# A change to a kernel

A Trainium2 kernel in raw Bass. Each change is traced through the code before it is run; then its result is given, and at the end why.

## The inputs

From the reference program:

~~~python
D_MODEL = 2048
BATCH = 1
SEQ = 256
DEPTH = 2
MEM_LEN = 256
EPS = 1e-6
GDN_HEADS = 8
GDN_DK = 128
GDN_DV = 128
GDN_CONV = 4
GDN_CHUNK = 64
LRU_WIDTH = D_MODEL // 2
LRU_BLOCKS = 8
LRU_BLOCK = LRU_WIDTH // LRU_BLOCKS
LRU_CONV = 4
LRU_C = 8.0
SWA_HEADS = 32
SWA_KV_HEADS = 8
SWA_GROUP = SWA_HEADS // SWA_KV_HEADS
SWA_HD = 64
SWA_WINDOW = 128
SWA_BLOCK = 128
ROPE_THETA = 10000.0
X_HEADS = 4
X_HD = 128
D_FF = 5632
FFN_CONV = 3
GDN_QK = GDN_HEADS * GDN_DK
GDN_V = GDN_HEADS * GDN_DV
GDN_QKV = 2 * GDN_QK + GDN_V
HYB_SIZES = (GDN_QKV, GDN_V, GDN_HEADS, GDN_HEADS, LRU_WIDTH, LRU_WIDTH)
HYB_IN = GDN_QKV + GDN_V + 2 * GDN_HEADS + 2 * LRU_WIDTH
HYB_MIX = GDN_V + LRU_WIDTH
SWA_Q = SWA_HEADS * SWA_HD
SWA_KV = SWA_KV_HEADS * SWA_HD
SWA_SIZES = (SWA_Q, SWA_KV, SWA_KV)
SWA_IN = SWA_Q + 2 * SWA_KV
X_INNER = X_HEADS * X_HD
N_EVEN = (DEPTH + 1) // 2
N_ODD = DEPTH // 2
kernel_name = 'hybrid_gdn_rglru_swa_trunk'
~~~

The reference program's inputs, by name, type and shape:

~~~text
x: float32 [1, 256, 2048]
mem: float32 [1, 256, 2048]
positions: int32 [1, 256]
norm_mix: float32 [2, 2048]
norm_cross: float32 [2, 2048]
norm_mem: float32 [2, 2048]
norm_ffn: float32 [2, 2048]
xq_w: float32 [2, 2048, 512]
xkv_w: float32 [2, 2048, 1024]
xo_w: float32 [2, 512, 2048]
xq_norm: float32 [2, 128]
xk_norm: float32 [2, 128]
ffn_in_w: float32 [2, 2048, 11264]
ffn_conv_w: float32 [2, 3, 5632]
ffn_conv_b: float32 [2, 5632]
ffn_out_w: float32 [2, 5632, 2048]
hyb_in_w: float32 [1, 2048, 6160]
hyb_out_w: float32 [1, 2048, 2048]
gdn_conv_w: float32 [1, 4, 3072]
gdn_a_log: float32 [1, 8]
gdn_dt_bias: float32 [1, 8]
gdn_norm: float32 [1, 128]
lru_conv_w: float32 [1, 4, 1024]
lru_conv_b: float32 [1, 1024]
lru_wr: float32 [1, 8, 128, 128]
lru_br: float32 [1, 1024]
lru_wi: float32 [1, 8, 128, 128]
lru_bi: float32 [1, 1024]
lru_lambda: float32 [1, 1024]
swa_in_w: float32 [1, 2048, 3072]
swa_out_w: float32 [1, 2048, 2048]
swa_q_norm: float32 [1, 64]
swa_k_norm: float32 [1, 64]
swa_sinks: float32 [1, 32]
~~~

## The kernel

This version passes the check below. Parts that the changes do not touch are left out, as marked.

~~~python
import math
from contextlib import ExitStack
import numpy as np
import concourse.bass as bass
from concourse import mybir
F32 = mybir.dt.float32
F32R = mybir.dt.float32r
I32 = mybir.dt.int32
ALU = mybir.AluOpType
ACT = mybir.ActivationFunctionType
AX = mybir.AxisListType
P = 128
# ... lines 13 to 18 left out
HEADS = 8
# ... lines 20 to 29 left out
F_FF = 5632
FT = F_FF // P
FFN_CHUNKS = (16, 16, 12)
NK = 4
# ... lines 34 to 37 left out
PAIRS = HEADS // 2
# ... lines 39 to 44 left out
XO = [MEM[1] + 16, 0]
FFN = [XO[0] + 8, 0]
FFN_PIECES = sum(2 * (c // 2) * 4 + 8 * (c // 4) for c in FFN_CHUNKS)
SWKV = FFN[0] + FFN_PIECES
# ... lines 49 to 57 left out
S_PHASE = {"x": 0, "mem0": 1, "mix0": 2, "xo0": 3, "ffn0": 4, "mix1": 5, "xo1": 6}
# ... lines 59 to 65 left out
def constants():
# ... lines 67 to 93 left out
    freq = (1.0 / (np.float32(10000.0) ** (np.arange(0, 64, 2, dtype=np.float32) / np.float32(64)))).astype(np.float32)
# ... lines 95 to 120 left out
def trunk(nc, a, out):
    ctx = ExitStack()
    with ctx:
        def sb(name, shape, dt=F32, scope=ctx):
            return scope.enter_context(nc.sbuf_tensor(name, shape, dt))
# ... lines 126 to 145 left out
        def c_(name, n=P):
            return cst[:, CONST[name]:CONST[name] + n]
# ... lines 148 to 193 left out
        with s2:
            xsq = sb("x_sq", [P, 2, 512], scope=s2)
# ... lines 196 to 213 left out
            with s4:
                posi = sb("pos_int", [P, TOK], I32, scope=s4)
                cosb = sb("cos", [P, TOK], scope=s4)
                sinb = sb("sin", [P, TOK], scope=s4)
                ang = sb("angle", [P, 3, TOK], scope=s4)
# ... lines 219 to 238 left out
        SW = ctx.enter_context(nc.psum_tensor("stream", [P, 4, 512], F32))
        BK = ctx.enter_context(nc.psum_tensor("bank", [P, 4, 512], F32))
        ST = [SW[:, i, :] for i in range(2)]
        B = [BK[:, i, :] for i in range(4)] + [SW[:, i, :] for i in (2, 3)]
# ... lines 243 to 259 left out
        pieces_done, group_evac = sem("pieces_done"), sem("group_evac")
        dve_link, act_link = sem("dve_link"), sem("act_link")
# ... lines 262 to 291 left out
        gt_conv, gt_silu, ffn_act, ffn_right = sem("ffn_conv_done"), sem("ffn_silu"), sem("ffn_act"), sem("ffn_cross_copied")
        pos_loaded, ang_ready, trig_ready = sem("pos_loaded"), sem("angles"), sem("trig")
# ... lines 294 to 314 left out
        GROUP = stage_groups()
# ... lines 316 to 329 left out
        def _(sp):
            xv_ = a["x"].rearrange("b (t p) d -> p (b t) d", p=P)
            sp.dma_start(cst[:, 0:2 * P], a["consts"][:, 0:2 * P]).then_inc(ident_loaded, 16)
            def load(n, k, turn, src, rows, c0):
                if not isinstance(n, int) or n >= NRAW:
                    sp.wait_ge(lo_split, n - NRAW + 1)
                sp.dma_start(raw[:, k], src[rows:rows + NK * P, bass.ds(c0, COLS)]
                             .rearrange("(k p) c -> p k c", p=P)).then_inc(w_loaded[k], 16)
            def load_group(n, src, c0, quarters=4):
                for q in range(quarters):
                    if n == HYB:
                        sp.dma_start(x_tok[:, :, 512 * q:512 * q + 512], xv_[:, :, 512 * q:512 * q + 512]).then_inc(x_loaded[q], 16)
                    load(n + q, (n + q) % NRAW, 0, src, q * NK * P, c0)
# ... lines 343 to 346 left out
            for p in range(PAIRS):
# ... lines 348 to 352 left out
            def load_common(layer, mixout):
                for t in range(32):
                    g, q = mix_order(layer, t)
                    load(MIXOUT[layer] + t, t % NRAW, 0, mixout, q * NK * P, g * COLS)
# ... lines 357 to 362 left out
                for c, size, tile, n, g in ffn_parts(layer):
                    with sp.Fori(0, size // 2) as i:
                        for half in range(2):
                            for q in range(4):
                                load(n + 4 * half + q + i * 8, q, 0, a["ffn_in_w"][layer], q * NK * P,
                                     half * F_FF + tile * P + i * COLS)
                    n += 4 * size
                    quarters = size // 4
                    for g in range(8):
                        for q in range(quarters):
                            load(n + g * quarters + q, (g * quarters + q) % NRAW, 0, a["ffn_out_w"][layer],
# ... lines 374 to 376 left out
            for g in range(4):
                load_group(SWKV + 4 * g, a["swa_in_w"][0], SWA_HEADS * SWA_HD + g * COLS)
# ... lines 379 to 384 left out
        def _(pool):
# ... lines 386 to 407 left out
            def load_mem(layer, quarters):
                mv = a["mem"].rearrange("b (t p) d -> p (b t) d", p=P)
                for j in quarters:
# ... lines 411 to 413 left out
            def add_squares(name):
                phase, turn = S_PHASE[name], POOLED.index(name)
                pool.wait_ge(ss_done, ss_total(phase - 1))
                for g in range(1, 7):
                    pool.wait_ge(sq_ready, 8 * phase + g + 1)
                    if g == 1:
                        nc.gpsimd.tensor_tensor(sacc[:], xsq[:, 0], xsq[:, 1], ALU.add).then_inc(sq_added, 1)
                    else:
                        pool.wait_ge(sq_added, 6 * turn + g - 1)
                        nc.gpsimd.tensor_tensor(sacc[:], sacc[:], xsq[:, g % 2], ALU.add).then_inc(sq_added, 1)
            load_mem(0, range(4))
# ... lines 425 to 434 stand in the diff
            link = Link(act, act_link)
            f = nc.scalar.activation
            def two(ap):
                return ap.rearrange("p (k c) -> p k c", k=2)
            def split(n, i=0):
# ... lines 440 to 443 left out
                if n >= NSPLIT:
                    act.wait_ge(pieces_done, n - NSPLIT + 1 + 8 * i)
                nc.scalar.copy(whi[:, k], raw[:, n % NRAW]).then_inc(hi_split, 1)
            loaded = [None]
            def tables(name):
                if loaded[0] != name:
                    nc.scalar.preload_act_table_set(name)
                loaded[0] = name
            LN_EXP, SILU, GELU = "natural_log_exp_and_others", "silu_and_others", "gelu_apprx_tanh_and_others"
            def square(phase, g, src, dst):
# ... lines 454 to 458 left out
                f(dst, src, ACT.Square).then_inc(sq_ready, 1)
            def row_rstd(phase):
                act.wait_ge(ss_done, ss_total(phase))
                tables(LN_EXP)
                link(f(rtmp[:], B[5 if phase == S_PHASE["mem0"] else 0][:, 0:TOK], ACT.Ln, bias=eps_col, scale=1.0 / D))
                f((rstd_m if phase == S_PHASE["mem0"] else rstd)[:], rtmp[:], ACT.Exp, scale=-0.5).then_inc(rstd_guess, 1)
            gains = a["norm_mix"].rearrange("a b -> (a b)").rearrange("(r c) -> r c", c=P)
            act.dma_start(prow[0:2 * KT, 0, :], gains).then_inc(gain_loaded, 16)
            tables(LN_EXP)
# ... lines 468 to 473 left out
            def x_hi(g):
# ... lines 475 to 477 left out
                src = x_bank(g)
                for b in range(2):
                    last = nc.scalar.activation(h[:, 2 * g + b, 0, :], src[:, b * TOK:b * TOK + TOK], ACT.Copy, scale=pcol("norm_mix", 2 * g + b))
                last.then_inc(h_hi, 1)
                nc.scalar.copy(xT[:, 2 * g:2 * g + 2, :], two(src[:])).then_inc(xt_copied, 1)
# ... lines 483 to 499 left out
            def gates(t):
                if t == 5:
                    act.wait_ge(b_loaded, 64)
                    tables(LN_EXP)
# ... lines 504 to 507 left out
                if t == 9:
                    tables(LN_EXP)
# ... lines 510 to 512 left out
            def head_square(ni, g, src, dst):
                act.wait_ge(group_evac, g + 1)
                if ni:
                    act.wait_ge(n_ss, ni)
                f(dst, src, ACT.Square).then_inc(n_sq, 1)
            def head_rstd(ni, bank, dst, width):
# ... lines 519 to 521 left out
                tables(LN_EXP)
                link(f(dst, bank, ACT.Ln, bias=eps_col, scale=1.0 / width))
                f(dst, dst, ACT.Exp, scale=-0.5).then_inc(n_r, 1)
# ... lines 525 to 533 left out
            def gdn_front(p, t):
# ... lines 535 to 570 left out
                if t == 15:
                    act.wait_ge(group_evac, 6 * p + 4)
# ... lines 573 to 587 left out
                if t == 23:
                    act.wait_ge(group_evac, 6 * p + 6)
                    f(gl_, gl_, ACT.Gelu_apprx_tanh).then_inc(gate_out, 1)
            def gdn_tail(p, t):
                if t == 0:
                    act.wait_ge(uw_done, p + 1)
                    if p:
                        act.wait_ge(ws_done, 3 * p)
                    nc.scalar.copy(wsb[:], B[3][:]).then_inc(w_ready, 1)
                    tables(LN_EXP)
                    act.wait_ge(lru_ln, 4 * p + 1)
                    f(rt[:], rt[:], ACT.Exp).then_inc(lru_ln, 1)
                    f(l1, l2[:], ACT.Ln, bias=one_col).then_inc(lru_ln, 1)
                    f(l2[:], l2[:], ACT.Ln, scale=2.0, bias=ldiv[:, 4:5]).then_inc(lru_ln, 1)
                if t == 1:
                    act.wait_ge(lru_dif, p + 1)
                    f(l2[:], l2[:], ACT.Exp, scale=0.5, bias=lnhalf_col).then_inc(lru_root, 1)
                if t == 7:
                    act.wait_ge(os_done, 4 * p + 4)
                    f(osq, B[5][:], ACT.Square).then_inc(o_sq, 1)
                if t == 8:
                    act.wait_ge(o_ss, p + 1)
                    tables(LN_EXP)
                    link(f(ro[:], B[4][:], ACT.Ln, bias=eps_col, scale=1.0 / DK))
                    f(ro[:], ro[:], ACT.Exp, scale=-0.5).then_inc(o_r, 1)
            def mem_quarter(layer, j):
                if layer == 0:
                    for g in (2 * j, 2 * j + 1):
# ... lines 616 to 618 left out
                        square(S_PHASE["mem0"], g, B[g % 2][:], msq[g % 2])
            def mem_side(layer, t):
                n0, s, r = ((qb, kb, vbuf) if layer == 0 else (nraw, nsq, nr))
                g = t // 4
                if t in (3, 7):
                    head_square(N_MEM[layer] + g, GROUP[MEM[layer]] + g, n0[:], s[:])
# ... lines 625 to 630 left out
            for p in range(PAIRS):
                for t in range(PAIR_TICKS):
# ... lines 633 to 635 left out
                    if p:
                        gdn_tail(p - 1, t)
                    else:
                        gates(t)
                    if p == PAIRS - 1 and t >= 21:
                        mem_quarter(0, t - 21)
            def residual(phase, start, g, ticks):
                act.wait_ge(group_evac, GROUP[start] + g + 1)
                square(phase, g, xT[:, 2 * g:2 * g + 2, :], xsq[:, g % 2])
            def cross(layer):
# ... lines 646 to 656 left out
                def scale(j):
# ... lines 658 to 660 left out
                    tables(LN_EXP)
# ... lines 662 to 664 left out
            def common(layer):
                def mixout(t, cast=True):
# ... lines 667 to 669 left out
                    if q == 3:
                        residual(S_PHASE[f"mix{layer}"], MIXOUT[layer], g, 4)
# ... lines 672 to 674 left out
                        mixout(t - 32, t != 34)
                        swa_side(t)
                    first = 9
                for t in range(first, 32):
# ... lines 679 to 689 stand in the diff
                        scale(0)
                    if layer and t == 5:
                        exps(0)
                        exps(1)
# ... lines 694 to 715 left out
                for g in range(8):
# ... lines 717 to 719 left out
                    residual(S_PHASE[f"xo{layer}"], XO[layer], g, 1)
                row_rstd(S_PHASE[f"xo{layer}"])
                tables(SILU)
                for c, size, tile, n, g0 in ffn_parts(layer):
                    done = (tile // 2) + layer * (FT // 2)
                    with act.Fori(0, size // 2) as i:
                        for t in range(8):
                            split(n + t + AHEAD, i)
                            if t in (3, 7):
                                act.wait_ge(pieces_done, n + t + 1 + 8 * i)
                                nc.scalar.copy(two(frt[:, t // 4]), wide(g0 + t // 4)[:, :, TOK:512]).then_inc(ffn_right, 1)
# ... lines 731 to 734 left out
                    g0 += size
                    q = size // 4
                    for g in range(8):
                        for t in range(q):
                            split(n + g * q + t + AHEAD)
# ... lines 740 to 745 stand in the diff
                act.wait_ge(oT_done, g + 1)
                if g >= 2:
                    act.wait_ge(o_stored[g % 2], 16 * (g // 2))
                nc.scalar.copy(ost[:, g % 2].rearrange("p t (k c) -> p k t c", k=2),
# ... lines 750 to 758 left out
            def swa_side(t):
# ... lines 760 to 768 left out
                if t >= 5 and g < 8 and t == 4 * g + 5:
                    for n in range(2):
# ... lines 771 to 773 left out
                        for i in range(4):
                            k = 4 * n + i
                            src = score_cols(i, n)
                            f(sc[:, i, 0:P] if n == 0 else sc[:, i, P:384], src, ACT.Exp, scale=rq[:, k:k + 1],
# ... lines 778 to 782 left out
                if g < 8 and t == 4 * g + 3:
                    swa_rope(N_ROPE + 2 + g, GROUP[SWQ] + g, 3)
                g = (t - 4) // 4
                if t >= 4 and g < 8 and t == 4 * g + 4:
                    ni = N_ROPE + 2 + g
                    act.wait_ge(n_ss, ni + 1)
                    act.wait_ge(n_out, ni)
                    tables(LN_EXP)
                    link(f(rq_log, B[0][:, 0:8], ACT.Ln, bias=eps_col, scale=1.0 / SWA_HD))
# ... lines 792 to 811 stand in the diff
                if t in (4, 8):
                    swa_rope(N_ROPE + g - 1, 0, 4)
                if t in (8, 12):
                    act.wait_ge(ksw_done, g - 1)
                    nc.scalar.copy(kTs[:, 2 * (g - 2):2 * g - 2, :], B[2][:].rearrange("p (k c) -> p k c", k=2)).then_inc(ksw_ready, 1)
# ... lines 817 to 829 left out
        def _(dve):
# ... lines 831 to 835 left out
                k = n % NSPLIT
                dve.wait_ge(hi_split, n + 1 + 8 * i)
                v.tensor_tensor(wlo[:, k], raw[:, n % NRAW], whi[:, k].bitcast(F32), ALU.subtract).then_inc(lo_split, 1)
            def two(ap):
                return ap.rearrange("p (k c) -> p k c", k=2)
            def evac_scaled(dst, start, gi, n, i=0, rows=rstd):
                dve.wait_ge(pieces_done, n + 1 + 8 * i)
                r = rows[:].unsqueeze(1).to_broadcast([P, 2, TOK])
                v.tensor_tensor(dst, two(ST[gi % 2][:]), r, ALU.mult).then_inc(group_evac, 1)
            def refine(r, u, total, width):
                link(v.scalar_tensor_tensor(u, total, EPS * width, r, ALU.add, ALU.mult))
                link(v.scalar_tensor_tensor(u, u, -0.5 / width, r, ALU.mult, ALU.mult))
                return v.scalar_tensor_tensor(r, u, 1.5, r, ALU.add, ALU.mult)
            def refine_rows(phase):
                dve.wait_ge(rstd_guess, phase + 1)
                mem = phase == S_PHASE["mem0"]
                refine((rstd_m if mem else rstd)[:], rtmp[:], B[5 if mem else 0][:, 0:TOK], D).then_inc(rstd_ready, 1)
                dve.wait_ge(rstd_ready, phase + 1)
            def split_act(dst, src, done):
                link(v.tensor_copy(act_[:, dst, 0, :], src))
                v.tensor_tensor(act_[:, dst, 1, :], src, act_[:, dst, 0, :].bitcast(F32), ALU.subtract).then_inc(done, 1)
            def split_h(g, src, gain, k):
                for b in range(2):
                    s = src[:, b * TOK:b * TOK + TOK]
                    last = v.tensor_scalar(h[:, 2 * g + b, 0, :], s, pcol(gain, k + 2 * g + b), None, ALU.mult)
                link(last)
                for b in range(2):
                    s = src[:, b * TOK:b * TOK + TOK]
# ... lines 864 to 866 left out
            def conv(pad, dst, name, col, stride, taps, bias=None):
                for b in range(2):
                    if bias is None:
                        last = v.tensor_scalar(dst[:, b * TOK:b * TOK + TOK], pad[:, b, taps - 1:taps - 1 + TOK],
                                               par[:, col(taps - 1, b)], None, ALU.mult)
                    else:
                        last = v.tensor_scalar(dst[:, b * TOK:b * TOK + TOK], pad[:, b, taps - 1:taps - 1 + TOK],
                                               par[:, col(taps - 1, b)], par[:, bias(b)], ALU.mult, ALU.add)
                for j in range(taps - 1):
                    link(last)
                    for b in range(2):
                        d = dst[:, b * TOK:b * TOK + TOK]
                        last = v.scalar_tensor_tensor(d, pad[:, b, j:j + TOK], par[:, col(j, b)], d, ALU.mult, ALU.add)
                return last
            for k, value in enumerate((EPS, math.log(DK ** -0.5), math.log(0.5), 1.0, 1e-18)):
# ... lines 882 to 910 left out
            v.tensor_reduce(x_total, x_ss.rearrange("p (t q) -> p t q", t=TT), AX.X, ALU.add).then_inc(rtok_sum, 1)
# ... lines 912 to 921 left out
            def gates(t):
                if t == 5:
# ... lines 924 to 929 left out
                    link(v.tensor_tensor(c3(lp[:, 2, 0:16]), ba[:, :, 8:16], rowp[:, 1, :].unsqueeze(1).to_broadcast([P, TT, 8]), ALU.add))
# ... lines 931 to 962 left out
            def hyb_front(p, t):
                n = HYB + PAIR_TICKS * p + t
                j, gi = t // 4, 6 * p + t // 4
# ... lines 966 to 1002 left out
                if t in (3, 7, 13):
                    if t == 13:
                        j, gi, n = 2, gi - 1, n - 2
# ... lines 1006 to 1012 left out
                    dve.wait_ge(group_evac, gi + 1)
# ... lines 1014 to 1024 left out
                if t >= 15 and t % 2:
                    dve.wait_ge(tu_done, 5 * p + level)
                    dve.wait_ge(tu_ready, 6 * p + level)
                    if level < 5:
                        v.tensor_tensor(W4[:, 1:3, 0:TOK], W4[:, 1:3, 0:TOK], two(B[3][:]), ALU.subtract).then_inc(tu_ready, 1)
# ... lines 1030 to 1039 left out
                if t == 19:
                    pad = pads[:, gi % 2]
                    dve.wait_ge(group_evac, gi + 1)
# ... lines 1043 to 1103 left out
            def mem_quarter(layer, j):
                dve.wait_ge(pieces_done, (MEM[0] - 4 + j if layer == 0 else XQ[0] + 4 + j) + 1)
                for g in (2 * j, 2 * j + 1):
                    if layer == 0:
                        dve.wait_ge(sq_ready, 8 * S_PHASE["mem0"] + g + 1)
# ... lines 1109 to 1111 left out
            for p in range(PAIRS):
                for t in range(PAIR_TICKS):
# ... lines 1114 to 1129 left out
                    if p == PAIRS - 1 and t >= 21:
                        mem_quarter(0, t - 21)
            def mem_side(layer, t):
                n0, s, r = ((qb, kb, vbuf) if layer == 0 else (nraw, nsq, nr))
                g = t // 4
                if t % 4 == 3:
# ... lines 1136 to 1140 left out
                    evac_scaled(two(n0[:]), MEM[layer], GROUP[MEM[layer]] + g, MEM[layer] + t, rows=rstd_m)
                if t in (4, 8):
                    head_norm(N_MEM[layer] + g - 1, n0, r, s, B[0], xk[layer][:, 2 * (g - 1):2 * g, :], key_gain[:, layer:layer + 1])
            def head_norm(ni, src, r, s, bank, dst, gain):
                dve.wait_ge(n_r, ni + 1)
                link(refine(r[:], s[:], bank[:], X_HD))
                v.scalar_tensor_tensor(dst, two(src[:]), gain, two(r[:]), ALU.mult, ALU.mult).then_inc(n_out, 1)
            def residual(gi, g, n, gain, k, bank=None):
                dve.wait_ge(pieces_done, n + 1)
                x2 = xT[:, 2 * g:2 * g + 2, :]
                v.tensor_tensor(x2, two(ST[gi % 2] if bank is None else bank), x2, ALU.add).then_inc(group_evac, 1)
                if gain:
                    dve.wait_ge(group_evac, gi + 1)
                    split_h(g, x2.rearrange("p k c -> p (k c)"), gain, k)
            def cross(layer):
                def negmax(h):
                    dve.wait_ge(xs_done, 4 * layer + h + 1)
                    link(v.tensor_reduce(xmx[:, h, 0:2], two(x_scores(layer, h)[:]), AX.X, ALU.max))
                    v.tensor_tensor(xmx[:, h, 2:4], xmx[:, h, 0:2], neg_xrq[:, 2 * h:2 * h + 2], ALU.mult).then_inc(xneg, 1)
                def norm(h):
                    dve.wait_ge(xexp, 4 * layer + h + 1)
                    link(v.reciprocal(xmx[:, h, 0:2], xmx[:, h, 4:6]))
                    v.tensor_tensor(two(xp[:, h % 2]), two(xp[:, h % 2]), xmx[:, h, 0:2].unsqueeze(2).to_broadcast([P, 2, TOK]),
# ... lines 1164 to 1175 left out
            def ffn(layer):
# ... lines 1177 to 1179 left out
                for c, size, tile, n, g0 in ffn_parts(layer):
                    cw = PCOL["ffn_conv_w"] + 3 * FT * layer + tile
                    cb = PCOL["ffn_conv_b"] + FT * layer + tile
                    done = (tile // 2) + layer * (FT // 2)
                    with dve.Fori(0, size // 2) as i:
                        link.start(i, 6)
                        for t in range(8):
                            split(n + t + AHEAD, i)
                            if t in (3, 7):
                                dve.wait_ge(ffn_right, 2 * done + t // 4 + 1 + 2 * i)
                                both = wide(g0 + t // 4)
                                v.tensor_tensor(two(frt[:, t // 4]), both[:, :, 0:TOK], two(frt[:, t // 4]), ALU.add).then_inc(group_evac, 1)
                                dve.wait_ge(group_evac, g0 + t // 4 + 1 + 2 * i)
                            if t == 3:
                                link(v.tensor_tensor(gpad[:, 0, :, 2:2 + TOK], two(frt[:, 0]),
                                                     rstd[:].unsqueeze(1).to_broadcast([P, 2, TOK]), ALU.mult))
                                conv(gpad[:, 0], gcv[:, 0], None, lambda k, b: bass.ds(cw + FT * k + b + 2 * i, 1), 0, 3,
                                     bias=lambda b: bass.ds(cb + b + 2 * i, 1)).then_inc(gt_conv, 1)
                            if t == 6:
                                dve.wait_ge(gt_silu, done + 1 + i)
                                link(v.tensor_tensor(two(gcv[:, 0]), two(gcv[:, 0]),
                                                     rstd[:].unsqueeze(1).to_broadcast([P, 2, TOK]), ALU.mult))
                            if t == 7:
                                link(v.tensor_tensor(fup[:], frt[:, 1], gcv[:, 0], ALU.mult))
                                split_act(bass.ds(2 * i, 2), two(fup[:]), ffn_act)
                        link.end(size // 2)
                    n += 4 * size
                    g0 += size
                    q = size // 4
                    for g in range(8):
# ... lines 1210 to 1212 left out
                        dve.wait_ge(pieces_done, n + g * q + q)
                        x2, both = xT[:, 2 * g:2 * g + 2, :], wide(g0 + g)
                        link(v.tensor_tensor(x2, both[:, :, TOK:512], x2, ALU.add))
                        v.tensor_tensor(x2, both[:, :, 0:TOK], x2, ALU.add).then_inc(group_evac, 1)
# ... lines 1217 to 1222 stand in the diff
                    g, q = mix_order(layer, t)
                    if q == 3:
                        residual(GROUP[MIXOUT[layer]] + g, g, MIXOUT[layer] + t, "norm_cross", KT * layer,
                                 B[1] if layer and g == 2 else None)
# ... lines 1227 to 1237 left out
                for t in range(8):
                    split(XQ[layer] + t + AHEAD)
                    if t == 1:
                        refine_rows(S_PHASE[f"mix{layer}"])
                    if t in (3, 7):
                        evac_scaled(xq[:, t // 4 * 2:t // 4 * 2 + 2, :], 0, GROUP[XQ[layer]] + t // 4, XQ[layer] + t)
# ... lines 1244 to 1279 left out
                for g in range(8):
                    split(XO[layer] + g + AHEAD)
                    residual(GROUP[XO[layer]] + g, g, XO[layer] + g, "norm_ffn", KT * layer)
                refine_rows(S_PHASE[f"xo{layer}"])
                ffn(layer)
            def rope(t, ni, gi, n, dst, gain, sem_out):
                r = ni - N_ROPE
                if t == 3:
# ... lines 1288 to 1293 left out
                    evac_scaled(two(nraw[:]), 0, gi, n)
                if t == 5:
                    dve.wait_ge(n_r, ni + 1)
                    link(refine(nr[:], nsq[:], B[0][:], SWA_HD))
                    v.scalar_tensor_tensor(two(nraw[:]), two(nraw[:]), pcol(gain, 0), two(nr[:]), ALU.mult, ALU.mult).then_inc(n_out, 1)
                if t == 7:
                    dve.wait_ge(rot_done, r + 1)
                    dve.wait_ge(trig_ready, 2)
                    v.tensor_tensor(two(nsq[:]), two(B[1][:]), sinb[:].unsqueeze(1).to_broadcast([P, 2, TOK]), ALU.mult)
                    link(v.tensor_tensor(two(nraw[:]), two(nraw[:]), cosb[:].unsqueeze(1).to_broadcast([P, 2, TOK]), ALU.mult))
                    v.tensor_tensor(dst, two(nraw[:]), two(nsq[:]), ALU.add).then_inc(sem_out, 1)
            by_half = lambda ap: ap.rearrange("p (k b) -> p b k", b=2)
            def shift(g, n):
# ... lines 1307 to 1309 left out
                v.tensor_tensor(sst[:, 3, h4], sst[:, 1, h4], sinks[:, 4 * g:4 * g + 4], ALU.add).then_inc(s_neg, 1)
            def softmax_in(g):
# ... lines 1312 to 1314 left out
                link(v.tensor_reduce(sst[:, 0, 6:8], two(B[4][:]), AX.X, ALU.max))
                shift(g, 1)
            def softmax_out(g, n):
# ... lines 1318 to 1320 left out
                link(v.tensor_tensor(sst[:, 5, h4], sst[:, 2, h4], sst[:, 4, h4], ALU.add))
# ... lines 1322 to 1328 left out
            def swa_side(t):
# ... lines 1330 to 1333 left out
                if g < 8 and t == 4 * g + 3:
                    rope(3, N_ROPE + 2 + g, GROUP[SWQ] + g, SWQ + t, None, None, None)
                g = (t - 4) // 4
                if t >= 4 and g < 8 and t == 4 * g + 4:
# ... lines 1338 to 1341 left out
                    v.tensor_tensor(two(nr[:]), two(B[1][:]), sinb[:].unsqueeze(1).to_broadcast([P, 2, TOK]), ALU.mult)
                    link(v.tensor_tensor(two(nraw[:]), two(nraw[:]), q_cos.unsqueeze(1).to_broadcast([P, 2, TOK]), ALU.mult))
                    v.tensor_tensor(two(qf[:]), two(nraw[:]), two(nr[:]), ALU.add).then_inc(q_rot, 1)
# ... lines 1345 to 1353 left out
                if t >= 11 and t == 4 * g + 11:
                    dve.wait_ge(pv_done, g + 1)
                    split_act(slice(2 * g, 2 * g + 2), two(B[5][:]), swa_out)
            for t in range(16):
                split(MEM[0] + t + AHEAD)
                if t == 1:
                    refine_rows(S_PHASE["mem0"])
                hyb_tail(PAIRS - 1, t)
                if t == 0:
# ... lines 1363 to 1387 stand in the diff
                if t in (7, 11):
                    rope(7, N_ROPE + g - 1, 0, 0, kTt[:, 2 * (g - 1):2 * g, :], "swa_k_norm", kT_done)
                if g < 2 and k == 3:
                    rope(3, N_ROPE + g, GROUP[SWKV] + g, SWKV + t, None, "swa_k_norm", kT_done)
                if t == 13:
                    dve.wait_ge(trig_ready, 2)
                    gain = pcol("swa_q_norm", 0)
                    v.tensor_scalar(q_cos, cosb[:], gain, SWA_HD ** -0.5, ALU.mult, ALU.mult)
                    v.tensor_scalar(q_rotm, c_("rot"), gain, SWA_HD ** -0.5, ALU.mult, ALU.mult)
                    v.tensor_copy(ident_r, ident)
                    for k in range(2):
                        v.tensor_copy(band_r[:, k * P:k * P + P], c_("band", 256)[:, P:256])
                    v.tensor_copy(band_r[:, TOK:512], c_("band", 256))
                    v.tensor_scalar(neg_sinks, sinks[:], -1.0, None, ALU.mult).then_inc(q_tables, 1)
                    dve.wait_ge(q_tables, 1)
                if t in (11, 15):
# ... lines 1404 to 1406 left out
                    evac_scaled(two(nraw[:]), 0, GROUP[SWKV] + g, SWKV + t)
# ... lines 1408 to 1413 left out
        def _(pe):
            mm = nc.tensor.matmul
            def two(ap):
                return ap.rearrange("p (k c) -> p k c", k=2)
            def transpose(o, i):
                return nc.tensor.transpose(o, i, ident)
            def piece(n, gi, q, last_q, src, kts, bank=None):
                k = n % NSPLIT
                pe.wait_ge(lo_split, n + 1)
                if q == 0 and gi >= 2 and bank is not B[1]:
                    pe.wait_ge(group_evac, gi - 1)
                if bank is None:
                    bank = ST[gi % 2]
                for m in range(2):
                    for kk, kt in enumerate(kts):
                        o = bank[:, m * TOK:m * TOK + TOK]
                        w = slice(m * P, m * P + P)
                        first = q == 0 and m == 0 and kk == 0
                        final = q == last_q and kk == len(kts) - 1
                        mm(o, whi[:, k, kk, w], src[:, kt, 0, :], start=first, stop=False, skip_group_check=True)
                        mm(o, whi[:, k, kk, w], src[:, kt, 1, :], start=False, stop=False, skip_group_check=True)
                        last = mm(o, wlo[:, k, kk, w], src[:, kt, 0, :], start=False, stop=final, skip_group_check=True)
                last.then_inc(pieces_done, 1)
            def wide_piece(n, gi, q, kts, i, src=h, last_q=3):
                k = n % NSPLIT
                pe.wait_ge(lo_split, n + 1 + 8 * i)
                if q == 0:
                    pe.wait_ge(group_evac, gi - 1 + 2 * i)
                bank = wide(gi)
                for m in range(2):
                    for kk, kt in enumerate(kts):
                        w = slice(m * P, m * P + P)
                        mm(bank[:, m, :], whi[:, k, kk, w], src[:, kt, :, :], start=(q == 0 and kk == 0), stop=False, skip_group_check=True)
                        last = mm(bank[:, m, 0:TOK], wlo[:, k, kk, w], src[:, kt, 0, :], start=False,
                                  stop=(q == last_q and kk == len(kts) - 1), skip_group_check=True)
                last.then_inc(pieces_done, 1)
            def tick(start, t, src, quarters=4, ready=None):
                g, q = t // quarters, t % quarters
                if ready:
                    ready(q)
                piece(start + t, GROUP[start] + g, q, quarters - 1, src, range(NK * q, NK * q + NK))
            def h_is(phase):
                return lambda q: pe.wait_ge(h_ready, 8 * H_PHASE[phase] + 2 * q + 2)
            def sum_squares(name, g, sq, bank):
                phase = S_PHASE[name]
                if name in POOLED:
                    if g == 6:
                        pe.wait_ge(rstd_ready, phase)
                        pe.wait_ge(sq_added, 6 * POOLED.index(name) + 6)
                        for b in range(2):
                            mm(bank[:, 0:TOK], ones, sacc[:, b * TOK:b * TOK + TOK], start=(b == 0), stop=False, skip_group_check=True)
                    if g == 7:
                        pe.wait_ge(sq_ready, 8 * phase + 8)
                        for b in range(2):
                            last = mm(bank[:, 0:TOK], ones, sq[:, 1, b * TOK:b * TOK + TOK], start=False, stop=(b == 1), skip_group_check=True)
                        last.then_inc(ss_done, 1)
                    return
                pe.wait_ge(sq_ready, 8 * phase + g + 1)
                if g == 0 and phase:
                    pe.wait_ge(rstd_ready, phase)
                for b in range(2):
                    last = mm(bank[:, 0:TOK], ones, (sq[g % 2] if isinstance(sq, list) else sq[:, g % 2])[:, b * TOK:b * TOK + TOK], start=(g == 0 and b == 0),
                              stop=(g == 7 and b == 1), skip_group_check=True)
                last.then_inc(ss_done, 1)
# ... lines 1478 to 1498 left out
            def gates(t):
# ... lines 1500 to 1520 left out
                if t == 9:
                    pe.wait_ge(g_ready, 1)
                    pe.wait_ge(c_loaded, 16)
                    mm(B[4][:, 256:272], c_("tri"), gg, start=True, stop=True)
                    mm(B[4][:, 272:288], c_("chunk"), gg, start=True, stop=True).then_inc(gc_done, 1)
            def units(bank, lhs, rhs):
                for u in range(4):
                    s = slice(u * P, u * P + P)
                    last = mm(bank[:, s], lhs[:, s], rhs if rhs.shape[1] == P else rhs[:, s], start=True, stop=True)
                return last
            def chunks(bank, o, lhs, rhs):
                for u in range(4):
                    for c in range(2):
                        rows, s = slice(CHUNK * c, CHUNK * c + CHUNK), slice(u * CHUNK, u * CHUNK + CHUNK)
                        last = mm(bank[rows, o + u * CHUNK:o + u * CHUNK + CHUNK], lhs[rows, s], rhs[rows, s], start=True, stop=True)
                return last
            def chunk_grams(bank, o, lhs, rhs):
                for u in range(4):
                    for c in range(2):
                        rows, s = slice(CHUNK * c, CHUNK * c + CHUNK), slice(u * P + CHUNK * c, u * P + CHUNK * c + CHUNK)
                        last = mm(bank[rows, o + u * CHUNK:o + u * CHUNK + CHUNK], lhs[:, s], rhs[:, s], start=True, stop=True)
                return last
            def chunk_turns(bank, src):
# ... lines 1544 to 1597 left out
            def hyb_tail(p, t):
# ... lines 1599 to 1618 left out
                if t in (1, 3, 5, 7):
# ... lines 1620 to 1624 left out
                    if c == 0 and p == PAIRS - 1:
                        pe.wait_ge(rstd_ready, S_PHASE["mem0"] + 1)
# ... lines 1627 to 1644 left out
            def mem_quarter(layer, j):
# ... lines 1646 to 1648 left out
                elif layer == 0:
                    pe.wait_ge(ri_tanh, PAIRS)
                    pe.wait_ge(gdn_out, PAIRS - 1)
                else:
                    pe.wait_ge(rstd_ready, S_PHASE["mix0"] + 1)
# ... lines 1654 to 1674 left out
            def head_ss(ni, s, bank, w=None):
# ... lines 1676 to 1678 left out
                mm(bank[:], w if w is not None else ones, s[:], start=True, stop=True).then_inc(n_ss, 1)
            def mem_side(layer, t):
# ... lines 1681 to 1684 left out
                if t in (12, 16):
                    pe.wait_ge(group_evac, GROUP[MEM[layer]] + g)
# ... lines 1687 to 1693 left out
            def cross(layer):
                def scores(h):
                    if h in (0, 2):
                        pe.wait_ge(group_evac, GROUP[XQ[layer]] + 1 + h // 2)
# ... lines 1698 to 1728 left out
                def sums(j):
# ... lines 1730 to 1732 left out
                    if layer and j == 0:
                        pe.wait_ge(rstd_ready, S_PHASE["mix1"] + 1)
# ... lines 1735 to 1741 left out
            def xo_heads(g, heads):
                n, gi = XO[1] + g, GROUP[XO[1]] + g
                k = n % NSPLIT
                pe.wait_ge(xo_out, 4 + heads[-1] + 1)
                if heads[0] == 0:
                    pe.wait_ge(lo_split, n + 1)
                    pe.wait_ge(group_evac, gi - 1)
                for m in range(2):
                    for kt in heads:
                        o = ST[gi % 2][:, m * TOK:m * TOK + TOK]
# ... lines 1752 to 1755 left out
                if heads[-1] == 3:
                    last.then_inc(pieces_done, 1)
            def common(layer):
# ... lines 1759 to 1765 left out
                mix, xo = f"mix{layer}", f"xo{layer}"
                def mixout(t):
# ... lines 1768 to 1772 left out
                    piece(MIXOUT[layer] + t, GROUP[MIXOUT[layer]] + g, q, 3, act_, range(NK * q, NK * q + NK), B[1] if third else None)
# ... lines 1774 to 1777 left out
                for t in range(9 * layer, 32):
                    mixout(t)
                    if layer == 0 and t == 0:
                        mem_side(0, 16)
                    g = {10: 0, 11: 1, 12: 2}.get(t) if layer and t <= 12 else t // 4 - 1 if t % 4 == 0 and t else None
# ... lines 1783 to 1793 stand in the diff
                        scores(0)
                        scores(1)
                    if layer and t == 7:
                        turn(0)
                        turn(1)
# ... lines 1799 to 1828 left out
                for g in range(8):
                    if layer and g < 2:
                        xo_heads(g, (2, 3))
                    else:
                        if g == 0:
                            pe.wait_ge(xo_out, 4)
                        piece(XO[layer] + g, GROUP[XO[layer]] + g, 0, 0, act_, range(4))
                    if layer == 0 and g == 0:
                        mem_side(1, 16)
                    if g:
                        if g == 1:
                            pe.wait_ge(n_out, 6 + 12 * layer)
                        sum_squares(xo, g - 1, xsq, B[0])
                sum_squares(xo, 7, xsq, B[0])
                ffn(layer)
            def ffn(layer):
                ph = H_PHASE[f"xo{layer}"]
                for c, size, tile, n, g0 in ffn_parts(layer):
                    done = (tile // 2) + layer * (FT // 2)
                    with pe.Fori(0, size // 2) as i:
                        for half in range(2):
                            for q in range(4):
                                if c == 0:
                                    pe.wait_ge(h_ready, 8 * ph + 2 * q + 2)
                                wide_piece(n + 4 * half + q, g0 + half, q, range(4 * q, 4 * q + 4), i)
                    n += 4 * size
                    g0 += size
                    q_ = size // 4
                    for g in range(8):
# ... lines 1858 to 1870 stand in the diff
                pe.wait_ge(group_evac, g0 + g + 1)
                if g >= 2:
                    pe.wait_ge(o_staged, g - 1)
                for b in range(2):
                    for t in range(TT):
                        o = b * TOK + t * P
                        last = transpose(B[1 + g % 2][:, o:o + P], xT[:, 2 * g + b, t * P:t * P + P])
                last.then_inc(oT_done, 1)
            def rope(t, ni):
                if t == 4:
                    head_ss(ni, nsq, B[0], c_("half"))
                if t == 7:
                    pe.wait_ge(n_out, ni + 1)
                    mm(B[1][:], c_("rot"), nraw[:], start=True, stop=True).then_inc(rot_done, 1)
            def swa_side(t):
                g = (t - 4) // 4
                if t >= 4 and g < 8 and t == 4 * g + 4:
                    ni = N_ROPE + 2 + g
                    pe.wait_ge(group_evac, GROUP[SWQ] + g + 1)
# ... lines 1890 to 1897 left out
                    halves = c_("half")[:, 0:P:64]
# ... lines 1899 to 1912 left out
                if t >= 5 and g < 8 and t == 4 * g + 5:
# ... lines 1914 to 1920 left out
                    mm(two(B[4][:]), ident_r, band_r[:, TOK:512].unsqueeze(1).to_broadcast([P, 2, TOK]), start=True, stop=False,
# ... lines 1922 to 1946 left out
            def swa_v(j):
                pe.wait_ge(group_evac, GROUP[SWKV] + 3 + j)
# ... lines 1949 to 1955 left out
            for t in range(16):
# ... lines 1957 to 1959 left out
                    mem_quarter(0, 3)
                hyb_tail(PAIRS - 1, t)
                if t == 0:
                    mem_sums(3)
                mem_side(0, t)
# ... lines 1965 to 1970 stand in the diff
                    rope(4, N_ROPE + g - 1)
                if t in (7, 11):
                    rope(7, N_ROPE + g - 1)
                if t in (8, 12):
# ... lines 1975 to 1977 left out
                    mm(B[2][:], c_("swap"), kTt[:, 2 * (g - 2):2 * g - 2, :], start=True, stop=True).then_inc(ksw_done, 1)
                if t == 13:
                    swa_v(0)
            for t in range(32):
                tick(SWQ, t, h, ready=h_is("ffn0"))
# ... lines 1983 to 1990 left out
def kernel(**inputs):
# ... lines 1992 to 1994 left out
    arrays = {f"in_{name}": np.ascontiguousarray(inputs[name]) for name in _INS}
# ... lines 1996 to 2002 left out
~~~

## The check

Each version is built for the chip and then run in the instruction-level simulator with its race detector on. The run must end, and the outputs must be finite and agree with the reference within bounds. A version can fail by a data race, a semaphore race, a deadlock, NaN or inf, wrong values, a read of memory that it has not written, or a refusal by the build. The simulator fills memory that was never written with NaN and refuses most reads of bytes that still belong to an earlier tile.

## Change 1, to the kernel above

~~~diff
--- before.py
+++ after.py
@@ -425,10 +425,10 @@
             load_mem(1, range(1))
             add_squares("mix0")
             load_mem(1, range(1, 4))
-            add_squares("ffn0")
-            pool.wait_ge(pieces_done, SWKV)
+            pool.wait_ge(ffn_act, FT // 2)
             pool.dma_start(posi[:], a["positions"].rearrange("b s -> (b s)").partition_broadcast(P)).then_inc(pos_loaded, 16)
             pool.dma_start(sinks[:], a["swa_sinks"].rearrange("a h -> (a h)").partition_broadcast(P)).then_inc(pos_loaded, 16)
+            add_squares("ffn0")
             add_squares("mix1")
         @block.scalar
         def _(act):
@@ -679,11 +679,12 @@
                     mixout(t)
                     if t == 0:
                         mem_side(0, 16)
-                row_rstd(S_PHASE[f"mix{layer}"])
                 ni = N_XQ[layer]
                 exps, copy, scale = cross(layer)
                 for t in range(8):
                     split(XQ[layer] + t + AHEAD)
+                    if t == 0:
+                        row_rstd(S_PHASE[f"mix{layer}"])
                     if t in (3, 7):
                         head_square(ni + t // 4, GROUP[XQ[layer]] + t // 4, xq_flat(t // 4), nsq[:])
                     if t == 4:
@@ -740,6 +741,10 @@
                             if c == 2 and layer == 1 and g and t == 1:
                                 store(g - 1)
                         if c == 2 and layer == 0:
+                            if g == 5:
+                                act.wait_ge(ang_ready, 1)
+                                f(sinb[:], ang[:, 0, :], ACT.Sin).then_inc(trig_ready, 1)
+                                f(cosb[:], ang[:, 1, :], ACT.Sin).then_inc(trig_ready, 1)
                             act.wait_ge(group_evac, g0 + g + 1)
                             square(S_PHASE["ffn0"], g, xT[:, 2 * g:2 * g + 2, :], xsq[:, g % 2])
             def store(g):
@@ -792,20 +797,17 @@
                     f(rq, rq_log, ACT.Exp, scale=-0.5).then_inc(n_r, 1)
             for t in range(16):
                 split(MEM[0] + t + AHEAD)
-                gdn_tail(PAIRS - 1, t)
                 if t == 0:
                     mem_quarter(0, 3)
+                gdn_tail(PAIRS - 1, t)
                 if t == 1:
                     row_rstd(S_PHASE["mem0"])
                 mem_side(0, t)
             common(0)
-            row_rstd(S_PHASE["ffn0"])
-            act.wait_ge(ang_ready, 1)
-            tables(SILU)
-            f(sinb[:], ang[:, 0, :], ACT.Sin).then_inc(trig_ready, 1)
-            f(cosb[:], ang[:, 1, :], ACT.Sin).then_inc(trig_ready, 1)
             for t in range(16):
                 split(SWKV + t + AHEAD)
+                if t == 0:
+                    row_rstd(S_PHASE["ffn0"])
                 g, k = t // 4, t % 4
                 if g < 2 and k == 3:
                     swa_rope(N_ROPE + g, GROUP[SWKV] + g, 3)
@@ -1217,6 +1219,27 @@
                         if norm:
                             dve.wait_ge(group_evac, g0 + g + 1)
                             split_h(g, x2.rearrange("p k c -> p (k c)"), "norm_mix", KT)
+                            angles(g)
+            def angles(g):
+                c1 = 6.28125
+                c2 = float(np.float32(2 * math.pi - c1).view(np.int32) & -4096) and float(
+                    (np.array(np.float32(2 * math.pi - c1)).view(np.int32) & -4096).view(np.float32))
+                c3_ = 2 * math.pi - c1 - c2
+                if g == 1:
+                    dve.wait_ge(pos_loaded, 32)
+                    link(v.tensor_copy(ang[:, 2, :], posi[:]))
+                    link(v.tensor_scalar(ang[:, 0, :], ang[:, 2, :], c_("freq", 1), None, ALU.mult))
+                    link(v.tensor_scalar(ang[:, 1, :], ang[:, 0, :], 1.0 / (2 * math.pi), None, ALU.mult))
+                    link(v.tensor_scalar(ang[:, 1, :], ang[:, 1, :], 12582912.0, None, ALU.add))
+                    link(v.tensor_scalar(ang[:, 1, :], ang[:, 1, :], -12582912.0, None, ALU.add))
+                if g == 2:
+                    for part in (c1, c2, c3_):
+                        link(v.scalar_tensor_tensor(ang[:, 0, :], ang[:, 1, :], -part, ang[:, 0, :], ALU.mult, ALU.add))
+                if g == 3:
+                    link(v.tensor_scalar(ang[:, 0, :], ang[:, 0, :], -3.1415925, 3.1415925, ALU.max, ALU.min))
+                    link(v.tensor_scalar(ang[:, 1, :], ang[:, 0, :], -1.0, None, ALU.mult))
+                    link(v.tensor_tensor(ang[:, 1, :], ang[:, 1, :], ang[:, 0, :], ALU.min))
+                    v.tensor_scalar(ang[:, 1, :], ang[:, 1, :], math.pi / 2, None, ALU.add).then_inc(ang_ready, 1)
             def common(layer):
                 def mixout(t):
                     split(MIXOUT[layer] + t + AHEAD)
@@ -1363,25 +1386,10 @@
                     mem_quarter(0, 3)
                 mem_side(0, t)
             common(0)
-            dve.wait_ge(pos_loaded, 32)
-            link(v.tensor_copy(ang[:, 2, :], posi[:]))
-            link(v.tensor_scalar(ang[:, 0, :], ang[:, 2, :], c_("freq", 1), None, ALU.mult))
-            link(v.tensor_scalar(ang[:, 1, :], ang[:, 0, :], 1.0 / (2 * math.pi), None, ALU.mult))
-            link(v.tensor_scalar(ang[:, 1, :], ang[:, 1, :], 12582912.0, None, ALU.add))
-            link(v.tensor_scalar(ang[:, 1, :], ang[:, 1, :], -12582912.0, None, ALU.add))
-            c1 = 6.28125
-            c2 = float(np.float32(2 * math.pi - c1).view(np.int32) & -4096) and float(
-                (np.array(np.float32(2 * math.pi - c1)).view(np.int32) & -4096).view(np.float32))
-            c3_ = 2 * math.pi - c1 - c2
-            for part in (c1, c2, c3_):
-                link(v.scalar_tensor_tensor(ang[:, 0, :], ang[:, 1, :], -part, ang[:, 0, :], ALU.mult, ALU.add))
-            link(v.tensor_scalar(ang[:, 0, :], ang[:, 0, :], -3.1415925, 3.1415925, ALU.max, ALU.min))
-            link(v.tensor_scalar(ang[:, 1, :], ang[:, 0, :], -1.0, None, ALU.mult))
-            link(v.tensor_tensor(ang[:, 1, :], ang[:, 1, :], ang[:, 0, :], ALU.min))
-            v.tensor_scalar(ang[:, 1, :], ang[:, 1, :], math.pi / 2, None, ALU.add).then_inc(ang_ready, 1)
-            refine_rows(S_PHASE["ffn0"])
             for t in range(16):
                 split(SWKV + t + AHEAD)
+                if t == 1:
+                    refine_rows(S_PHASE["ffn0"])
                 g, k = t // 4, t % 4
                 if t in (5, 9):
                     rope(5, N_ROPE + g - 1, 0, 0, None, "swa_k_norm", kT_done)
@@ -1783,11 +1791,14 @@
                     if g is not None:
                         if g == 0:
                             pe.wait_ge(n_out, N_XQ[layer])
-                        sum_squares(mix, g, xsq, B[0])
-                sum_squares(mix, 7, xsq, B[0])
+                        if g < 6:
+                            sum_squares(mix, g, xsq, B[0])
                 scores, turn, pv, sums = cross(layer)
                 for t in range(8):
                     tick(XQ[layer], t, h, ready=h_is(mix))
+                    if t == 0:
+                        sum_squares(mix, 6, xsq, B[0])
+                        sum_squares(mix, 7, xsq, B[0])
                     if t == 4:
                         sums(0)
                     if layer and t == 4:
@@ -1858,13 +1869,8 @@
                         for q in range(q_):
                             pe.wait_ge(ffn_act, done + 2 * q + 2)
                             wide_piece(n + g * q_ + q, g0 + g, q, range(4 * q, 4 * q + 4), 0, act_, q_ - 1)
-                            if c == 2 and q == 0 and g:
-                                if layer == 0:
-                                    sum_squares("ffn0", g - 1, xsq, B[0])
-                                else:
-                                    out_turn(g0, g - 1)
-                    if c == 2 and layer == 0:
-                        sum_squares("ffn0", 7, xsq, B[0])
+                            if c == 2 and q == 0 and g and layer:
+                                out_turn(g0, g - 1)
                     if c == 2 and layer == 1:
                         out_turn(g0, 7)
             def out_turn(g0, g):
@@ -1965,6 +1971,9 @@
             common(0)
             for t in range(16):
                 tick(SWKV, t, h, ready=h_is("ffn0"))
+                if t == 0:
+                    sum_squares("ffn0", 6, xsq, B[0])
+                    sum_squares("ffn0", 7, xsq, B[0])
                 g = t // 4
                 if t in (4, 8):
                     pe.wait_ge(rstd_ready, S_PHASE["ffn0"] + 1)
~~~

### Trace

1. Hunks in order.
 - Pool: the `posi` and `sinks` DMAs move ahead of `add_squares("ffn0")`; their wait becomes `ffn_act >= FT // 2` in place of `pieces_done >= SWKV`.
 - ACT `common`: `row_rstd(mix)` moves behind `split(XQ+0+AHEAD)`.
 - ACT FFN: the two Sin activations (`ang` to `sinb`, `cosb`) move to chunk 2, layer 0, g == 5.
 - ACT tail: `mem_quarter(0, 3)` precedes `gdn_tail(3, 0)`; `row_rstd("ffn0")` moves into SWKV t == 0; `tables(SILU)` goes.
 - DVE: the angle arithmetic becomes `angles(g)` for g = 1, 2, 3 in the FFN; `refine_rows("ffn0")` moves to SWKV t == 1.
 - PE: mix sums 6 and 7 (bank `B[0]`) go behind XQ tick 0; ffn0 sums 6 and 7 go behind SWKV tick 0.

2. Pool count. FT = 5632/128 = 44, so the wait asks for 22. `split_act(..., ffn_act)` increments once per loop trip. Chunks 16, 16, 12 give 8 + 8 + 6 = 22 trips in layer 0. The PE's own wait agrees: in chunk 2, `done` = 32//2 = 16 and q = 2 asks 16 + 4 + 2 = 22. The wait is met when layer 0's last gate tile is split, and only DVE increments this semaphore. The count is right.

3. Does the earlier DMA overwrite something live? `posi`, `ang`, `sinb` and `cosb` belong to scope `s4`; what shares those bytes is in lines left out. FFN temporaries are the natural test. The 22nd `ffn_act` fires on the second instruction of `split_act`, which reads `fup` last. That follows `link(v.tensor_tensor(fup[:], frt[:, 1], gcv[:, 0], ...))`, which follows the conv from `gpad` and the silu wait `gt_silu`. So `frt`, `gcv`, `gpad` and `fup` are all finished with for layer 0. Still in use in the out-projection are `act_`, `h`, `xT`, `xsq`, `sacc`, `raw`, `whi`, `wlo`. `act_` (written by `swa_out` in layer 1), `h`, `raw`, `whi` and `wlo` are used while `sinb` is live in the attention, so they cannot share its bytes. Sharing with `posi` or `ang` alone cannot be judged from the print; nothing printed shows a conflict.

4. Pool order. Before the DMAs stand `add_squares("mix0")` and `load_mem(1, 1..3)`. Their pieces `MEM[1]` precede `XO[0] = MEM[1] + 16`, hence the FFN, so Pool reaches the new wait in time. The DMAs do not block Pool; `add_squares("ffn0")` then waits `ss_done >= ss_total(3)` and `sq_ready` 32 + g + 1. ACT's first ffn0 square comes after the same 22 loop trips, so Pool is not late by a cycle of waits.

5. Angles on DVE. At g = 1 DVE waits `pos_loaded` 32, which is both DMAs in full (16 each), so an intermediate count cannot satisfy it; the Trainium skill's DMA page says only the full 16 means all landed. Only layer 0 enters through `norm`, the flag that already guards the `norm_mix` split. g = 1 ends with a linked op, g = 2 has three linked accumulations into `ang[:, 0]`, g = 3 clamps, negates, takes the min, and adds pi/2 with `ang_ready`. Each dependent op sits behind `link(...)`, which matters because that skill says same-engine read-after-write on VectorE is unsafe without a semaphore. `ang[:, 1]` feeds g = 2 before g = 3 overwrites it. `c1`, `c2`, `c3_` are recomputed on every call, so the names exist. `angles` is defined in the engine body before `common(0)` runs. This is the same arithmetic as before.

6. Does ACT hang at g == 5? It waits `ang_ready` 1, made by DVE at g = 3. DVE at g = 3 needs `pieces_done` for chunk 2 group 3, whose splits ACT has issued by its g = 3 trips, and DVE's `lo` splits for those lie before as well. PE group 5 does not wait on the Sin. No cycle. Then `trig_ready` goes to 2, and its readers ask 2.

7. Activation table for Sin. `tables(SILU)` precedes the FFN; in the FFN only silu, copies and squares run in the printed lines. `row_rstd("ffn0")`, which selects LN_EXP, now follows. The removed `tables(SILU)` selected the same set for Sin, so Sin still finds it active. Afterwards `row_rstd` leaves LN_EXP and the Python tracker `loaded` agrees.

8. Mix sums. The names "mix0", "ffn0" and "mix1" are the Pool-added phases, and for those `sum_squares` issues nothing for g < 6, so `if g < 6` keeps only the g == 0 wait on `n_out`. PE order becomes XQ tick 0, then 6, then 7. Tick 0 needs `lo_split` XQ + 1, already produced through AHEAD, and `h_ready`. Sum 6 needs `sq_added` and `rstd_ready >= phase`; sum 7 needs `sq_ready` 8*phase + 8, whose squares ACT issues before XQ. ACT t == 0: split, then `row_rstd` waits `ss_done`. DVE t == 1 waits the `hi_split` that ACT issues after it. The chain runs ACT split 0, PE tick 0, PE sums, ACT rstd, ACT split 1, DVE refine: acyclic.

9. Could PE overwrite `B[0]` with `sums(0)` at t == 4 before DVE's refine reads it? The head sum needs the head square, `head_square` at t == 3 waits `group_evac` of XQ group 0, and DVE increments that in `evac_scaled` at t == 3, after `refine_rows` at t == 1. Layer 1 also waits `rstd_ready` of mix1. `evac_scaled` itself uses the refined `rstd` through the wait closing `refine_rows`. The layer-1 memory turn's `rstd_ready` mix0 + 1 wait stands after the sums on PE if it sits at or beyond t == 0's sum lines; its pieces are XQ + 4 + j.

10. ffn0 sums. Sum 6 waits `rstd_ready >= 4`, so xo0's read of `B[0]` is finished. Wide pieces take `SW`, the sums take `BK`'s first bank, so no bank is shared. DVE's first use of the new `rstd` is `rope(3, ...)` at t == 3, after refine at t == 1; PE's reuse of `B[0]` at t == 4 waits `rstd_ready` ffn0 + 1. The old `rstd` was last read in the gate loop, before any ffn0 square. For mix1, ACT's first write of `xsq` comes after `row_rstd`, thus after sum 7 read `xsq[1]`; Pool's `sacc` write waits `ss_total(4)`.

11. Swap of `mem_quarter(0, 3)` and `gdn_tail(3, 0)` on ACT. PE issues `mem_quarter(0, 3)` before `hyb_tail(3, 0)`, so the transposes ACT waits for do not depend on PE's tail. Could they depend on ACT's `gdn_tail(3, 0)`? The printed waits, `ri_tanh` PAIRS and `gdn_out` PAIRS-1, name earlier work. Squares g = 6, 7 reuse `msq[0]`, `msq[1]` and would need sums 4 and 5; only `mem_sums(3)` is printed after the tail, and the place of `mem_sums(2)` is left out. DVE runs `hyb_tail(3, 0)` first and may await `gdn_tail`, but ACT's squares do not show a wait on DVE's quarter 3. No cycle is visible, and banks `B[0]`, `B[1]` differ from `B[3]`.

12. Weighing. No fault is established. The riskiest new access is the early `posi`/`ang` write into `s4` while chunk 2 still runs; the line that closes it for FFN scratch is the 22nd `split_act(bass.ds(2 * i, 2), two(fup[:]), ffn_act)`. Residual doubt is the unseen overlap and the unseen waits behind the ACT swap. The forecast is that it passes.

Verdict before the run: it passes the check (chance of passing: 85 in 100).

### Result

The version failed with a data race.

~~~text
PsumBankConflict: PSUM bank conflict (core 0): DVE READ(stream) and the earlier PE WRITE(stream) both use PSUM bank 0, partitions 0-31, and nothing orders them: the earlier instruction is PE instruction #9539 and engine DVE is only synchronized with PE instructions through #9520.
Prior Instruction I-16014 :  PE Matmult out=[dt.float32@stream_set+256:[[2048, 128], [1, 256]]] in=[dt.float32r@h_set+1024:[[8192, 128], [1, 256]], dt.float32r@w_hi_set+640:[[4096, 128], [1, 128]]] start_tensor_calc=False stop_tensor_calc=False tile_size=(128, 128) tile_position=(0, 0) 
Current Instruction I-6455 : DVE TensorTensor wait:S[pieces_done]>=440 out=[dt.float32@xT_set+3584:[[4096, 128], [1, 512]]] in=[dt.float32@stream_set+256:[[2048, 128], [512, 2], [1, 256]], dt.float32@xT_set+3584:[[4096, 128], [1, 512]]] op=AluOpType.add  update:S[dve_link]++1
~~~

## Trying a fix

The DVE line is the first add of FFN layer 0's last output group: `xT_set+3584` is g = 7, and `wide(g0 + 7)` spans `stream` banks 0 and 1. Its wait, 440, equals SWKV, likely 176 + 264 pieces. The PE line is in `piece`, SWKV tick 0: m = 1, kk = 2, source `h`, bank `ST[0]`. `piece` waits only `group_evac >= gi - 1`, so the last wide group may still be unread; that distance suits one-bank groups, not a wide group over both `ST` banks. Formerly `sum_squares("ffn0", 7, xsq, B[0])` came first, and its `sq_ready` followed ACT's wait for that evacuation. Moving it behind tick 0 removed the order; step 10 missed this. PE needs `group_evac >= GROUP[SWKV]` before tick 0, leaving the sums where they moved. The XQ move follows one-bank groups, so it needs nothing.

~~~diff
--- before.py
+++ after.py
@@ -1971,4 +1971,6 @@
             common(0)
             for t in range(16):
+                if t == 0:
+                    pe.wait_ge(group_evac, GROUP[SWKV])
                 tick(SWKV, t, h, ready=h_is("ffn0"))
                 if t == 0:
~~~

`group_evac` reaches `GROUP[SWKV]` on the second add of group 7, which follows the linked first add, so both reads of the stream banks precede tick 0. DVE needs only the 440 pieces already issued for that, so no wait cycle appears. The second SWKV group already waits for this count. The remaining risk is a later fault in the moved SWKV or mix1 sums, which the failed run had not reached; the printed waits there hold. Chance of passing: 85 in 100.

The patched version passed the check.

The run confirms the missing order: one added wait clears the conflict, and no later fault shows; the patched version was not run on a chip. The patch cures the fault and keeps every hunk of the change. It gives up the overlap of SWKV tick 0 with DVE's evacuation of group 7. "likely 176 + 264" rests partly on left-out lines, and the repair does not depend on it. The try's "DVE needs only the 440 pieces" describes the wait of the add itself; DVE's own splits before it lie partly in left-out lines, and that the patch makes no wait cycle is shown by the run. The printed lines show no second place to mend.

## Why change 1 failed

A bank may be rewritten only after its last reader has finished, and a wait that leaves out the previous group is enough by itself only while neighbouring groups use different banks. Before the change, the wait of the last ffn0 sum carried the evacuation of FFN group 7 to PE; `h_is` at q = 0 covers only two h groups. A run on the chip can go wrong: the Trainium skill's PSUM page describes collision errors and wrong reads, and the matmuls can also overwrite unread sums.

The trace in hindsight. Step 10 stopped short: "Wide pieces take `SW`, the sums take `BK`'s first bank, so no bank is shared". That holds for the moved sums, but the step never compared tick 0, now first, with the FFN's last read. `ST = [SW[:, i, :] for i in range(2)]` puts that tick in `SW` too.

The orders that the moved ffn0 sum 7 carried were not listed, nor was `pe.wait_ge(group_evac, gi - 1)` in `piece` tested against a previous group of two banks. The body of `wide` is not printed, but its two-bank shape shows in the lines that read `both`.

Step 8 has the same gap for XQ tick 0, though there the preceding mix groups take one bank each, so alternation covers the layer 0 case; for layer 1 the body of `mix_order` is left out, and the passing run is the evidence. Steps 2 and 5 hold on recount: 8 + 8 + 6 = 22, and 16 + 16 = 32. Step 12's "No fault is established" fails with step 10, and the riskiest new access was tick 0's write, not the early `posi`/`ang` write.

To carry over. When an instruction that waits is moved behind others on its engine, list the orders that its wait gave to them, and see that each one they need still comes from some other wait. One place to look is a "previous but one" wait at which groups of different bank counts meet.
